# Attention score piece split, expert slot-list scatter pipelining with its semaphores, and expert weight prefetch order

A Trainium2 kernel in raw Bass, reviewed for correctness before it was run.

## The reference

~~~python
import math
import jax
import jax.numpy as jnp
from jax import lax
import numpy as np
D_MODEL = 1024
BATCH = 1
SEQ = 2048
DEPTH = 1
N_MIXERS = 2
N_DIFF_LAYERS = (DEPTH + N_MIXERS - 1) // N_MIXERS
N_RET_LAYERS = DEPTH // N_MIXERS
DIFF_HEADS = 8
DIFF_HEAD_DIM = D_MODEL // DIFF_HEADS // 2
DIFF_V_DIM = 2 * DIFF_HEAD_DIM
Q_BLOCK = 128
NUM_BUCKETS = 32
MAX_EXACT = NUM_BUCKETS // 2
MAX_DISTANCE = 128
RET_HEADS = 4
RET_QK_DIM = D_MODEL
RET_HEAD_DK = RET_QK_DIM // RET_HEADS
RET_V_DIM = 2 * D_MODEL
RET_HEAD_DV = RET_V_DIM // RET_HEADS
RET_CHUNK = 128
RET_IN_DIM = 2 * RET_QK_DIM + 2 * RET_V_DIM
N_GROUPS = 4
EXPERTS_PER_GROUP = 8
N_EXPERTS = N_GROUPS * EXPERTS_PER_GROUP
TOP_K_INNER = 2
EXPERT_FF = D_MODEL // 2
ROW_BLOCK = 128
RMS_EPS = 1e-6
SUBLN_EPS = 1e-5
kernel_name = "hybrid_diffattn_retnet_hmoe"
def rms_norm(x, g, eps=RMS_EPS):
    xf = x.astype(jnp.float32)
    y = xf * lax.rsqrt(jnp.mean(xf * xf, axis=-1, keepdims=True) + eps)
    return (y * g.astype(jnp.float32)).astype(x.dtype)
def t5_bucket(rel):
    n = jnp.maximum(rel, 0)
    is_small = n < MAX_EXACT
    nf = jnp.maximum(n, MAX_EXACT).astype(jnp.float32)
    large = MAX_EXACT + (jnp.log(nf / MAX_EXACT) / math.log(MAX_DISTANCE / MAX_EXACT)
                         * (NUM_BUCKETS - MAX_EXACT)).astype(jnp.int32)
    large = jnp.minimum(large, NUM_BUCKETS - 1)
    return jnp.where(is_small, n, large)
def diff_lambda_init(layer_idx):
    return 0.8 - 0.6 * math.exp(-0.3 * layer_idx)
def differential_attention(h, w_in, lam_qk, subln_g, w_out, rel_table, lambda_init):
    B, S, D = h.shape
    proj = h @ w_in
    q, k, v = jnp.split(proj, [D, 2 * D], axis=-1)
    q = q.reshape(B, S, DIFF_HEADS, 2, DIFF_HEAD_DIM).transpose(3, 0, 2, 1, 4)
    k = k.reshape(B, S, DIFF_HEADS, 2, DIFF_HEAD_DIM).transpose(3, 0, 2, 1, 4)
    v = v.reshape(B, S, DIFF_HEADS, DIFF_V_DIM).transpose(0, 2, 1, 3)
    lq = lam_qk.astype(jnp.float32)
    lam = (jnp.exp(jnp.sum(lq[0] * lq[1])) - jnp.exp(jnp.sum(lq[2] * lq[3]))
           + lambda_init)
    scale = DIFF_HEAD_DIM ** -0.5
    nb = S // Q_BLOCK
    qb = q.reshape(2, B, DIFF_HEADS, nb, Q_BLOCK, DIFF_HEAD_DIM).transpose(3, 0, 1, 2, 4, 5)
    kpos = jnp.arange(S)
    def block(args):
        qblk, bi = args
        qpos = bi * Q_BLOCK + jnp.arange(Q_BLOCK)
        rel = qpos[:, None] - kpos[None, :]
        bias = rel_table[t5_bucket(rel)].transpose(2, 0, 1).astype(jnp.float32)
        s = jnp.einsum('ibhqd,ibhkd->ibhqk', qblk, k).astype(jnp.float32) * scale + bias
        s = jnp.where(rel >= 0, s, -jnp.inf)
        p = jax.nn.softmax(s, axis=-1)
        a = p[0] - lam * p[1]
        return jnp.einsum('bhqk,bhkd->bhqd', a.astype(v.dtype), v)
    o = lax.map(block, (qb, jnp.arange(nb)))
    o = o.transpose(1, 0, 3, 2, 4).reshape(B, S, DIFF_HEADS, DIFF_V_DIM)
    o = rms_norm(o, subln_g, SUBLN_EPS) * (1.0 - lambda_init)
    return o.reshape(B, S, D) @ w_out
def rotate_every_two(x):
    x1 = x[..., ::2]
    x2 = x[..., 1::2]
    return jnp.stack((-x2, x1), axis=-1).reshape(x.shape)
def retention_chunkwise(q, k, v):
    B, H, S, DK = q.shape
    DV = v.shape[-1]
    C = RET_CHUNK
    N = S // C
    log_gamma = jnp.log(1.0 - 2.0 ** (-5.0 - jnp.arange(H, dtype=jnp.float32)))
    pos = jnp.arange(C, dtype=jnp.float32)
    dist = pos[:, None] - pos[None, :]
    inner_decay = jnp.where(dist[None] >= 0,
                            jnp.exp(jnp.maximum(dist, 0.0)[None] * log_gamma[:, None, None]),
                            0.0)
    q_decay = jnp.exp((pos + 1.0)[None] * log_gamma[:, None])
    k_decay = jnp.exp((C - 1.0 - pos)[None] * log_gamma[:, None])
    chunk_decay = jnp.exp(C * log_gamma)
    qc = q.reshape(B, H, N, C, DK)
    kc = k.reshape(B, H, N, C, DK)
    vc = v.reshape(B, H, N, C, DV)
    scores = jnp.einsum('bhncd,bhnmd->bhncm', qc, kc) * inner_decay[None, :, None]
    inner = jnp.einsum('bhncm,bhnmv->bhncv', scores, vc)
    def step(state, xs):
        qn, kn, vn = xs
        cross = jnp.einsum('bhcd,bhdv->bhcv', qn * q_decay[None, :, :, None], state)
        state = (state * chunk_decay[None, :, None, None]
                 + jnp.einsum('bhcd,bhcv->bhdv', kn * k_decay[None, :, :, None], vn))
        return state, cross
    xs = (qc.transpose(2, 0, 1, 3, 4), kc.transpose(2, 0, 1, 3, 4), vc.transpose(2, 0, 1, 3, 4))
    _, cross = lax.scan(step, jnp.zeros((B, H, DK, DV), jnp.float32), xs)
    cross = cross.transpose(1, 2, 0, 3, 4)
    return (inner + cross).reshape(B, H, S, DV)
def retention(h, w_in, w_out):
    B, S, D = h.shape
    proj = h @ w_in
    q, k, v, g = jnp.split(proj, [RET_QK_DIM, 2 * RET_QK_DIM, 2 * RET_QK_DIM + RET_V_DIM], axis=-1)
    q = q.reshape(B, S, RET_HEADS, RET_HEAD_DK).transpose(0, 2, 1, 3).astype(jnp.float32)
    k = k.reshape(B, S, RET_HEADS, RET_HEAD_DK).transpose(0, 2, 1, 3).astype(jnp.float32)
    k = k * (RET_HEAD_DK ** -0.5)
    v = v.reshape(B, S, RET_HEADS, RET_HEAD_DV).transpose(0, 2, 1, 3).astype(jnp.float32)
    angle = 1.0 / (10000.0 ** jnp.linspace(0.0, 1.0, RET_HEAD_DK // 2, dtype=jnp.float32))
    angle = jnp.repeat(angle, 2)
    phase = jnp.arange(S, dtype=jnp.float32)[:, None] * angle[None, :]
    sin, cos = jnp.sin(phase), jnp.cos(phase)
    q = q * cos + rotate_every_two(q) * sin
    k = k * cos + rotate_every_two(k) * sin
    o = retention_chunkwise(q, k, v)
    o = o * lax.rsqrt(jnp.mean(o * o, axis=-1, keepdims=True) + RMS_EPS)
    o = o.transpose(0, 2, 1, 3).reshape(B, S, RET_V_DIM).astype(h.dtype)
    o = jax.nn.silu(g) * o
    return o @ w_out
def hierarchical_moe(h, w_group, b_group, w_expert, b_expert, w_gate, w_up, w_down):
    B, S, D = h.shape
    T = B * S
    ht = h.reshape(T, D)
    tok = jnp.arange(T)
    g_probs = jax.nn.softmax((ht @ w_group + b_group).astype(jnp.float32), axis=-1)
    g_idx = jnp.argmax(g_probs, axis=-1)
    g_p = jnp.max(g_probs, axis=-1)
    e_logits = (ht @ w_expert + b_expert).astype(jnp.float32).reshape(T, N_GROUPS, EXPERTS_PER_GROUP)
    e_sel = e_logits[tok, g_idx]
    top_v, top_i = lax.top_k(e_sel, TOP_K_INNER)
    top_w = jax.nn.softmax(top_v, axis=-1) * g_p[:, None]
    expert_id = (g_idx[:, None] * EXPERTS_PER_GROUP + top_i).reshape(-1)
    weight = top_w.reshape(-1)
    token = jnp.repeat(tok, TOP_K_INNER)
    order = jnp.argsort(expert_id)
    s_e, s_tok, s_w = expert_id[order], token[order], weight[order]
    counts = jnp.zeros((N_EXPERTS,), jnp.int32).at[expert_id].add(1)
    padded = ((counts + ROW_BLOCK - 1) // ROW_BLOCK) * ROW_BLOCK
    pad_end = jnp.cumsum(padded)
    pad_start = pad_end - padded
    start = jnp.cumsum(counts) - counts
    n_assign = T * TOP_K_INNER
    dest = pad_start[s_e] + (jnp.arange(n_assign) - start[s_e])
    n_blocks = (n_assign + ROW_BLOCK - 1) // ROW_BLOCK + N_EXPERTS
    n_rows = n_blocks * ROW_BLOCK
    row_tok = jnp.zeros((n_rows,), jnp.int32).at[dest].set(s_tok.astype(jnp.int32))
    row_w = jnp.zeros((n_rows,), jnp.float32).at[dest].set(s_w)
    block_e = jnp.clip(jnp.searchsorted(pad_end, jnp.arange(n_blocks) * ROW_BLOCK, side='right'),
                       0, N_EXPERTS - 1)
    xr = ht[row_tok].reshape(n_blocks, ROW_BLOCK, D)
    def expert_block(args):
        xb, e = args
        return (jax.nn.silu(xb @ w_gate[e]) * (xb @ w_up[e])) @ w_down[e]
    yr = lax.map(expert_block, (xr, block_e)).reshape(n_rows, D)
    y = jnp.zeros((T, D), h.dtype).at[row_tok].add(yr * row_w[:, None].astype(h.dtype))
    return y.reshape(B, S, D)
def setup_inputs(seed: int = 0) -> dict:
    key = jax.random.key(seed)
    ks = jax.random.split(key, 20)
    def nrm(k, shape, scale):
        return jax.random.normal(k, shape, jnp.float32) * scale
    return {
        "x": nrm(ks[0], (BATCH, SEQ, D_MODEL), 1.0),
        "rel_bias_table": nrm(ks[1], (NUM_BUCKETS, DIFF_HEADS), 0.2),
        "norm_mix": 1.0 + nrm(ks[2], (DEPTH, D_MODEL), 0.01),
        "norm_ffn": 1.0 + nrm(ks[3], (DEPTH, D_MODEL), 0.01),
        "norm_final": 1.0 + nrm(ks[4], (D_MODEL,), 0.01),
        "diff_w_in": nrm(ks[5], (N_DIFF_LAYERS, D_MODEL, 3 * D_MODEL), D_MODEL ** -0.5),
        "diff_lambda_qk": nrm(ks[6], (N_DIFF_LAYERS, 4, DIFF_HEAD_DIM), 0.1),
        "diff_subln": 1.0 + nrm(ks[7], (N_DIFF_LAYERS, DIFF_V_DIM), 0.01),
        "diff_w_out": nrm(ks[8], (N_DIFF_LAYERS, D_MODEL, D_MODEL), D_MODEL ** -0.5),
        "ret_w_in": nrm(ks[9], (N_RET_LAYERS, D_MODEL, RET_IN_DIM), D_MODEL ** -0.5),
        "ret_w_out": nrm(ks[10], (N_RET_LAYERS, RET_V_DIM, D_MODEL), RET_V_DIM ** -0.5),
        "moe_w_group": nrm(ks[11], (DEPTH, D_MODEL, N_GROUPS), D_MODEL ** -0.5),
        "moe_b_group": nrm(ks[12], (DEPTH, N_GROUPS), 0.01),
        "moe_w_expert": nrm(ks[13], (DEPTH, D_MODEL, N_EXPERTS), D_MODEL ** -0.5),
        "moe_b_expert": nrm(ks[14], (DEPTH, N_EXPERTS), 0.01),
        "moe_w_gate": nrm(ks[15], (DEPTH, N_EXPERTS, D_MODEL, EXPERT_FF), D_MODEL ** -0.5),
        "moe_w_up": nrm(ks[16], (DEPTH, N_EXPERTS, D_MODEL, EXPERT_FF), D_MODEL ** -0.5),
        "moe_w_down": nrm(ks[17], (DEPTH, N_EXPERTS, EXPERT_FF, D_MODEL), EXPERT_FF ** -0.5),
    }
def reference(x, rel_bias_table, norm_mix, norm_ffn, norm_final, diff_w_in, diff_lambda_qk,
              diff_subln, diff_w_out, ret_w_in, ret_w_out, moe_w_group, moe_b_group,
              moe_w_expert, moe_b_expert, moe_w_gate, moe_w_up, moe_w_down):
    for i in range(DEPTH):
        hn = rms_norm(x, norm_mix[i])
        j = i // N_MIXERS
        if i % N_MIXERS == 0:
            mix = differential_attention(hn, diff_w_in[j], diff_lambda_qk[j], diff_subln[j],
                                         diff_w_out[j], rel_bias_table, diff_lambda_init(i))
        else:
            mix = retention(hn, ret_w_in[j], ret_w_out[j])
        x = x + mix
        x = x + hierarchical_moe(rms_norm(x, norm_ffn[i]), moe_w_group[i], moe_b_group[i],
                                 moe_w_expert[i], moe_b_expert[i], moe_w_gate[i],
                                 moe_w_up[i], moe_w_down[i])
    return rms_norm(x, norm_final)
_drawn_inputs = setup_inputs
def setup_inputs(seed=0):
    import zlib
    import numpy as np
    out = dict(_drawn_inputs(seed))
    spreads = {}
    factors = {'norm_mix': 3.012,
     'norm_ffn': 3.744,
     'norm_final': 5.755,
     'diff_subln': 3.761,
     'moe_b_group': 7.57,
     'moe_b_expert': 4.816}
    for name, (base, spread) in spreads.items():
        noise = np.random.default_rng([zlib.crc32(name.encode()), seed]).standard_normal(out[name].shape)
        drawn = base * np.exp(spread * noise) if base else spread * noise
        out[name] = jnp.asarray(drawn.astype(out[name].dtype))
    for name, factor in factors.items():
        out[name] = (out[name] * factor).astype(out[name].dtype)
    return out
~~~

## The kernel before

This version passed the check below.

Parts that the change does not touch are left out, as marked.

~~~python
from contextlib import ExitStack
import concourse.bass as bass
from concourse import mybir
F32 = mybir.dt.float32
F32R = mybir.dt.float32r
I32 = mybir.dt.int32
U32 = mybir.dt.uint32
ALU = mybir.AluOpType
ACT = mybir.ActivationFunctionType
AX = mybir.AxisListType
P = 128
SEQ = 2048
D = 1024
TILES = SEQ // P
KC = D // P
HEADS = 8
HALF = 64
NEG = -1e30
LOWEST = -3e38
LAMBDA_INIT = 0.8 - 0.6
POOL_NOT = 20
def gate(eng, sem, value, passed):
    eng.wait_ge(sem, value)
    eng.sem_inc(passed, 1)
def project(nc, io, keep, scratch, sem):
    GROUPS = SEQ // 512
    WB = 256
    QKB = 2 * D // WB
    VB = D // WB
    BLOCKS = QKB + VB
    x_rows = io["x"].rearrange("o (t p) d -> (o t) p d", p=P)
    w_rows = io["diff_w_in"].rearrange("o (c p) n -> p (o c) n", p=P)
    with ExitStack() as ctx:
        def sb(name, shape, dt=F32):
            return ctx.enter_context(nc.sbuf_tensor(name, shape, dt))
# ... lines 36 to 50 left out
        ps = ctx.enter_context(nc.psum_tensor("ps1", [P, 8, 512], F32))
# ... lines 52 to 64 left out
        BANKS = 8
        MEASURED = 6
        TURNED0, HN_LO0, NORMED0, INVERTED0, SQUARED0 = 4, 2, 1, 1, 1
        QK_FILLS = QKB * BANKS
        V_FILLS = VB * TILES
# ... lines 70 to 74 left out
        def _(sp):
# ... lines 76 to 78 left out
            for g in range(GROUPS):
# ... lines 80 to 82 left out
                for i in range(4):
                    if g >= 2:
                        sp.wait_ge(turned, (g - 2) * 4 + i + 1 + TURNED0)
                    sp.dma_start(x_tile(g, i), x_rows[g * 4 + i]).then_inc(x_in[g % 2 * 2 + i // 2], 16)
            sp.wait_ge(turned, 12 + TURNED0)
            sp.wait_ge(moved, 16)
# ... lines 89 to 129 left out
        def _(act):
            act.sem_inc(squared, 1)
            act.wait_ge(eps_set, 1)
            def measure(t):
                g, i = t // 4, t % 4
                act.wait_ge(x_in[g % 2 * 2 + i // 2], g // 2 * 32 + 32)
                act.wait_ge(squared, t + SQUARED0)
                nc.scalar.activation(ps[:, 6:8, :].rearrange("p a b -> p (a b)"), x_tile(g, i), ACT.Square,
# ... lines 138 to 165 left out
        def _(dve):
# ... lines 167 to 178 left out
            def scale(t):
# ... lines 180 to 186 left out
                nc.vector.scalar_tensor_tensor(out=x_tile(g, i), in0=x_tile(g, i), scalar=rstd[:, g % 2, i:i + 1],
                                               in1=g_row[:, :], op0=ALU.mult, op1=ALU.mult).then_inc(normed, 1)
            def split(b, slot, freed=None):
                dve.wait_ge(w_in, b * 16 + 16)
                if freed is not None:
                    dve.wait_ge(filled, freed + 1)
                nc.vector.tensor_copy(w_hi[:, slot], w_raw[:, :, :]).then_inc(w_hi_set, 1)
                dve.wait_ge(w_hi_set, b + 1)
                nc.vector.tensor_tensor(w_lo[:, slot], w_raw[:, :, :], w_hi[:, slot].bitcast(F32),
                                        ALU.subtract).then_inc(w_split, 1)
            def take(fill, dst, hi, src):
# ... lines 198 to 220 left out
        def _(pe):
# ... lines 222 to 236 left out
            TERMS = ((w_lo, hnT_hi), (w_hi, hnT_lo), (w_hi, hnT_hi))
# ... lines 238 to 267 left out
                                mm = pe.matmul(ps[:, n % 8, 0:WB], h[:, c, n * P:(n + 1) * P], w[:, half, c, :],
                                               start=k == 0, stop=k == 23)
                                k += 1
                        mm.then_inc(filled, 1)
def attend(nc, io, keep, scratch, sem):
    SCALE = HALF ** -0.5
    NEAR = 2 * P
    WIDE = 1024
    QUADS = (2, 0, 3, 1)
    LEAD = 72
    P0, P1 = 70 * 256, 24 * 256
    A_RING, V_LAG = 4, 2
    quads = [(h, j) for h in range(HEADS) for j in QUADS]
    rows = [(g, 4 * j + a) for g, (h, j) in enumerate(quads) for a in range(4)]
    pieces = []
    for r, (g, i) in enumerate(rows):
        w = (i + 1) * P
        for m in range(2):
            for k0, n in [(0, w)] if w <= WIDE else [(0, w - WIDE), (w - WIDE, WIDE)]:
                pieces.append((r, m, k0, n))
    units = [(g, k) for g, (h, j) in enumerate(quads) for k in range(4 * j + 4)]
    NG, NR, NC, NU = len(quads), len(rows), len(pieces), len(units)
    first_piece = [min(c for c in range(NC) if pieces[c][0] == r) for r in range(NR)]
    last_piece = [max(c for c in range(NC) if pieces[c][0] == r) for r in range(NR)]
    first_unit = [min(u for u in range(NU) if units[u][0] == g) for g in range(NG)]
    last_unit = [max(u for u in range(NU) if units[u][0] == g) for g in range(NG)]
    def tiles(u):
        g, k = units[u]
        return 4 - max(0, k - 4 * quads[g][1])
    BEGIN, END = -LEAD // 4, NU + 8
    slots, c, scored_cost, turned_cost = {}, 0, 0.0, 4 * BEGIN
    for n in range(BEGIN, END):
        start = c
        while c < NC and scored_cost < turned_cost + LEAD:
            scored_cost += pieces[c][3] / (2 * P)
            c += 1
        slots[n] = range(start, c)
        turned_cost += tiles(n) if 0 <= n < NU else 4
    slot_of = {c: n for n, cs in slots.items() for c in cs}
    def ring(capacity):
        at, live, offsets, frees, freed = 0, [], [], [], -1
        for r, (g, i) in enumerate(rows):
            w = (i + 1) * P
            if at + w > capacity:
                at = 0
            while any(o < at + w and at < o + n for _, o, n in live):
                freed = live.pop(0)[0]
            live.append((r, at, w))
            offsets.append(at)
            frees.append(freed)
            at += w
        return offsets, frees
# ... lines 320 to 341 left out
    with ExitStack() as ctx:
        def sb(name, shape, dt=F32):
            return ctx.enter_context(nc.sbuf_tensor(name, shape, dt))
        q_st = sb("q_st", [P, 2, 2, 2, 512], F32R)
        k_st = (keep["k0"], sb("k_st", [P, 2, SEQ], F32R))
        v_st = sb("v_st", [P, 2, TILES, P])
        near = sb("near", [P, 2, NEAR])
# ... lines 349 to 363 left out
        ps_s = ctx.enter_context(nc.psum_tensor("ps_s", [P, 2, WIDE], F32))
        ps_t = ctx.enter_context(nc.psum_tensor("ps_t", [P, 2, 512], F32))
        ps_o = ctx.enter_context(nc.psum_tensor("ps_o", [P, 2, 512], F32))
# ... lines 367 to 377 left out
        block = ctx.enter_context(nc.Block())
        def p0(r, k0, k1):
            return p0_ring[:, p0_at[r] + k0:p0_at[r] + k1]
        def p1(r, k0, k1):
            return p1_ring[:, p1_at[r] + k0:p1_at[r] + k1]
        def load_k(eng, h):
            for hl in range(2):
# ... lines 385 to 398 left out
        def _(sp):
# ... lines 400 to 409 left out
            for n in range(BEGIN, END):
                for g in range(2, NG):
                    if slot_of[last_piece[4 * (g - 2) + 3]] + 1 == n:
                        gate(sp, scored, last_piece[4 * (g - 2) + 3] + 1, passed)
                        load_q(sp, g)
                for h in range(2, HEADS):
                    if slot_of[last_piece[16 * (h - 2) + 15]] + 1 == n:
                        gate(sp, taken, last_piece[16 * (h - 2) + 15] + 1, passed)
                        load_k(sp, h)
                        load_near(sp, h)
                    if last_unit[4 * (h - 2) + 3] + V_LAG + 1 == n:
                        gate(sp, summed, last_unit[4 * (h - 2) + 3] + 1, passed)
                        load_v(sp, h)
                for g in range(NG):
                    if last_unit[g] + V_LAG + 4 == n:
                        h, j = quads[g]
                        gate(sp, o_set, g + 1, passed)
                        sp.dma_start(scratch["o"][j * 512:(j + 1) * 512, h * P:(h + 1) * P].rearrange("(a p) e -> p a e", a=4),
                                     o_sb[:, g % 2]).then_inc(o_out[g % 2], 16)
                if n == NU:
                    gate(sp, mixed, NR, passed)
                    sp.dma_start(keep["wo_raw"], io["diff_w_out"].rearrange("o (c p) n -> p (o c) n", p=P)
                                 [:, 0:KC // 2]).then_inc(wo_in, 16)
# ... lines 433 to 545 left out
        def _(pe):
            def score(c):
# ... lines 548 to 558 left out
                for j in range(0, n, 512):
                    e = min(512, n - j)
                    for hl in (1, 0):
                        mm = pe.matmul(ps_s[:, c % 2, j:j + e], q_st[:, g % 2, hl, m, a * P:(a + 1) * P],
                                       k_st[h % 2][:, m, k0 + j:k0 + j + e], start=hl == 1, stop=hl == 0)
                mm.then_inc(scored, 1)
            def ps_t_free(t):
                if t >= 2:
                    kind, x = turns[t - 2]
                    if kind == "T":
                        pe.wait_ge(t_out, x + 1)
                    else:
                        pe.wait_ge(o_set, x + 1)
            def turn(u):
# ... lines 573 to 610 left out
EXPERTS = 32
GROUPS_E = 4
PER_GROUP = EXPERTS // GROUPS_E
FF = 512
FC = FF // P
ROUTES = GROUPS_E + EXPERTS
SLOTS = EXPERTS * SEQ + P
BLOCKS_MAX = 2 * SEQ // P + EXPERTS
COLS = 8
GS, DS = 4, 2
GC, DC = KC // GS, FC // DS
# ... lines 622 to 627 left out
def mix_and_route(nc, io, keep, scratch, sem):
    with ExitStack() as ctx:
        def sb(name, shape, dt=F32):
            return ctx.enter_context(nc.sbuf_tensor(name, shape, dt))
# ... lines 632 to 664 left out
        junk = sb("junk", [P, 2, EXPERTS])
        slot_f, slot = sb("slot_f", [P, 2]), sb("slot", [P, 2, 2], I32)
        tok_f, tokw = sb("tok_f", [P, 1]), sb("tokw", [P, 2, 2, 2], I32)
        x5, e5 = sb("x5", [P, 2, 5]), sb("e5", [P, 2, 5])
# ... lines 669 to 671 left out
        ones, tri = sb("ones", [P, P]), sb("tri", [P, P])
        lanes, empty = sb("lanes", [P, SLOTS // P], I32), sb("empty", [P, SLOTS // P, 2], I32)
        cnt_i, nb_i = sb("cnt_i", [P, EXPERTS], I32), sb("nb_i", [P, EXPERTS], I32)
        nb, upto = sb("nb", [P, EXPERTS]), sb("upto", [P, EXPERTS])
# ... lines 676 to 678 left out
        ps_a = ctx.enter_context(nc.psum_tensor("ps_a", [P, D], F32))
        ps_b = ctx.enter_context(nc.psum_tensor("ps_b", [P, D], F32))
        ps_c = ctx.enter_context(nc.psum_tensor("ps_c", [P, D], F32))
        ps_d = ctx.enter_context(nc.psum_tensor("ps_d", [P, 512], F32))
        ps_e = ctx.enter_context(nc.psum_tensor("ps_e", [P, 512], F32))
        ident, start = keep["ident"], sb("start", [P, EXPERTS])
        s = lambda name: sem("c_" + name)
        wo_in = (sem("b_wo_in"), s("wo_in"))
        wo_hi_set, wo_split = s("wo_hi_set"), s("wo_split")
        o_in = [s("o_in0"), s("o_in1")]
        x_in = [s("x_in0"), s("x_in1")]
        const_in, made, gain_in, gain_set, index_set = (
            s("const_in"), s("made"), s("gain_in"), s("gain_set"), s("index_set"))
        squared, summed, rooted, inverted, normed = (s(n) for n in ("squared", "summed", "rooted", "inverted", "normed"))
        turned, oT_hi_set, oT_lo_set, projected, x2_set = (s(n) for n in ("turned", "oT_hi", "oT_lo", "projected", "x2"))
        squared2, rooted2, inverted2, h2_set = (s(n) for n in ("squared2", "rooted2", "inverted2", "h2"))
        x2_out, h2_out = [s("x2_out0"), s("x2_out1")], [s("h2_out0"), s("h2_out1")]
        turned2, h2T_set, routed, chosen, both_set = (s(n) for n in ("turned2", "h2T", "routed", "chosen", "both"))
        ranked, placed, slot_set, scattered, zeroed = (s(n) for n in ("ranked", "placed", "slot", "scattered", "zeroed"))
        freed, counted, tabled, tab_set = s("freed"), s("counted"), s("tabled"), s("tab_set")
        empty_set, weighed, exped = s("empty"), s("weighed"), s("exped")
        gu_in = [sem(f"d_gu_in{j}") for j in range(GS)]
        d_in = [sem(f"d_d_in{j}") for j in range(DS)]
        passed = sem("passed")
        x_rows = io["x"].rearrange("o (t p) d -> (o t) p d", p=P)
        TURNED0, OT_LO0, PROJECTED0, X2_0, H2T0, ROUTED0, BOTH0, SLOT0, SUMMED0 = 2, 1, 2, 1, 1, 1, 1, 1, 1
        OUT0, FREED0, ROOTED2_0 = 1, 2, 1
        DEEP = 5
        def steps(eng, step, after_first=None, before_loop=None):
            for n in range(DEEP):
                step(n, n % 2, n)
                if n == 0 and after_first:
                    after_first()
            if before_loop:
                before_loop()
            pairs = (TILES - 1 - DEEP) // 2
            with eng.Fori(0, pairs) as it:
                for j in range(2):
                    step(it * 2 + (DEEP + j), (DEEP + j) % 2, DEEP)
            for n in range(DEEP + 2 * pairs, TILES + DEEP):
                step(n, n % 2, n)
        def has(at, lag):
            return 0 <= at - lag < TILES
        def uses(t, q):
            return t * 8 - 8 * q if q else t * 8
        def tile_of(dram, t):
            return dram.rearrange("(t p) d -> t p d", p=P)[bass.ds(t, 1)].rearrange("o p d -> (o p) d")
        def route_sync(sp):
# ... lines 727 to 735 left out
            def step(n, par, at):
                if has(at, -1):
                    gate(sp, turned, n + TURNED0, passed)
                    sp.dma_start(o_t[:, 1 - par, :], tile_of(scratch["o"], n + 1)).then_inc(o_in[1 - par], 16)
                if has(at, 2):
                    t = n - 2
                    gate(sp, h2_set, t + 1, passed)
                    sp.dma_start(tile_of(scratch["x2"], t), x2[:, par, :]).then_inc(x2_out[par], 16)
                    sp.dma_start(tile_of(scratch["h2"], t), h2[:, par, :]).then_inc(h2_out[par], 16)
                if has(at, 0):
                    gate(sp, x2_out[par], uses(n, par) + OUT0, passed)
                    sp.dma_start(x2[:, par, :], x_rows[bass.ds(n, 1)].rearrange("o p d -> (o p) d")).then_inc(x_in[par], 16)
            steps(sp, step, before_loop=lambda: [load_gate_up(sp, io, keep["gu_raw"][:, 0], gu_in, 0, j) for j in range(GS)])
            gate(sp, projected, TILES + PROJECTED0, passed)
            for j in range(DS):
                sp.dma_start(keep["d_raw"][:, j, :, :], expert_rows(io["moe_w_down"], 0, j, DC)).then_inc(d_in[j], 16)
# ... lines 752 to 754 left out
            sp.dma_start(scratch["tab"], tabi[:, :]).then_inc(tab_set, 16)
            sp.wait_ge(tab_set, 17)
        def route_gpsimd(pool):
            pool.memset(empty[:, :, :], 0).then_inc(made, 1)
            pool.memset(ones[:, :], 1.0).then_inc(made, 1)
            pool.memset(one_e[:, :], 1.0).then_inc(made, 1)
            pool.memset(before[:, :], 0.0).then_inc(made, 1)
            pool.memset(lg[:, :], LOWEST).then_inc(made, 1)
            pool.memset(eps5[:, :], 1e-5).then_inc(made, 1)
            pool.memset(eps6[:, :], 1e-6).then_inc(made, 1)
            pool.iota(iota_e[:, :], pattern=[[1, EXPERTS]], base=0, channel_multiplier=0).then_inc(made, 1)
            pool.iota(iota_p[:, :], pattern=[[0, 1]], base=0, channel_multiplier=1).then_inc(made, 1)
            pool.iota(lanes[:, :], pattern=[[1, SLOTS // P]], base=0, channel_multiplier=SLOTS // P).then_inc(made, 1)
            pool.wait_ge(made, 10)
            pool.affine_select(out=tri[:, :], in_=ones[:, :], compare_op=ALU.is_gt, fill=0.0, base=0,
                               pattern=[[1, P]], channel_multiplier=-1).then_inc(made, 1)
            pool.wait_ge(empty_set, 1)
            pool.dma_start(scratch["slots"].rearrange("(p n) o -> p (n o)", p=P),
                           empty[:, :, :].rearrange("p n o -> p (n o)")).then_inc(zeroed, 16)
            pool.wait_ge(zeroed, 16)
            def step(n, par, at):
                if has(at, 5):
                    t, q = n - 5, 1 - par
                    gate(pool, slot_set, t + (1 + SLOT0), passed)
                    for k in range(2):
                        pool.indirect_dma_start(scratch["slots"], bass.IndirectOffsetOnAxis(ap=slot[:, q, k:k + 1], axis=0),
                                                tokw[:, q, k, :], None).then_inc(scattered, 16)
                    gate(pool, scattered, t * 32 + 32, passed)
                    pool.sem_inc(freed, 1)
            steps(pool, step)
            for k in range(2):
                pool.wait_ge(x2_out[k], 8 * TILES + OUT0)
                pool.wait_ge(h2_out[k], 8 * TILES + OUT0)
        def route_scalar(act):
            act.sem_inc(rooted2, ROOTED2_0)
            act.wait_ge(gain_set, 1)
            act.wait_ge(made, 10)
            def step(n, par, at):
                if has(at, 2):
                    t = n - 2
                    act.wait_ge(x2_set, t + (1 + X2_0))
                    act.wait_ge(rooted2, t + ROOTED2_0)
                    nc.scalar.activation(sq2[:, :], x2[:, par, :], ACT.Square, accum_out=ss2[:, :]).then_inc(squared2, 1)
                    act.wait_ge(squared2, t + 1)
                    nc.scalar.activation(rt2[:, :], ss2[:, :], ACT.Sqrt, bias=eps6[:, 0:1], scale=1.0 / D).then_inc(rooted2, 1)
                if has(at, 0):
                    act.wait_ge(o_in[par], uses(n, par) + 16)
                    act.wait_ge(summed, n + SUMMED0)
                    nc.scalar.activation(sq[:, :], o_t[:, par, :], ACT.Square).then_inc(squared, 1)
# ... lines 804 to 825 left out
        def route_vector(dve):
# ... lines 827 to 829 left out
            dve.sem_inc(both_set, BOTH0)
            dve.sem_inc(slot_set, SLOT0)
            dve.sem_inc(freed, FREED0)
            for k in range(2):
                dve.sem_inc(x2_out[k], OUT0)
                dve.sem_inc(h2_out[k], OUT0)
            dve.wait_ge(gain_in, 16)
            nc.vector.tensor_scalar(sub_gs[:, :], sub_g[:, :], 1.0 - LAMBDA_INIT, None, ALU.mult).then_inc(gain_set, 1)
            dve.wait_ge(made, 10)
            nc.vector.tensor_scalar(empty[:, :, 0], lanes[:, :], P - 1, SEQ, ALU.bitwise_and, ALU.bitwise_or
                                    ).then_inc(empty_set, 1)
            nc.vector.tensor_copy(iota_ef[:, :], iota_e[:, :]).then_inc(index_set, 1)
# ... lines 842 to 845 left out
            def chain(done, first):
                k = [0]
                def link(ins, alone=False):
                    k[0] += 1
                    ins.then_inc(done, 1)
                    if alone:
                        gate(dve, done, first + k[0], passed)
                    else:
                        dve.wait_ge(done, first + k[0])
                return link
            def step(n, par, at):
                if has(at, 2):
                    t = n - 2
                    dve.wait_ge(x_in[par], uses(t, par) + 16)
                    dve.wait_ge(projected, t + (1 + PROJECTED0))
                    nc.vector.tensor_tensor(x2[:, par, :], ps_b[:, :], x2[:, par, :], ALU.add).then_inc(x2_set, 1)
                    dve.wait_ge(rooted2, t + (1 + ROOTED2_0))
                    nc.vector.reciprocal(ri2[:, :], rt2[:, :]).then_inc(inverted2, 1)
                    dve.wait_ge(inverted2, t + 1)
                    dve.wait_ge(h2_out[par], uses(t, par) + OUT0)
                    nc.vector.scalar_tensor_tensor(out=h2[:, par, :], in0=x2[:, par, :], scalar=ri2[:, 0:1],
                                                   in1=g2_row[:, :], op0=ALU.mult, op1=ALU.mult).then_inc(h2_set, 1)
# ... lines 868 to 905 left out
                link(nc.vector.tensor_scalar(eid[:, q, :], ef[:, :], g8[:, 0:1], None, ALU.add))
                link(nc.vector.tensor_scalar(own[:, q, 0, :], iota_ef[:, :], eid[:, q, 0:1], None, ALU.is_equal))
                link(nc.vector.tensor_scalar(own[:, q, 1, :], iota_ef[:, :], eid[:, q, 1:2], None, ALU.is_equal))
                nc.vector.tensor_tensor(both[:, q, :], own[:, q, 0, :], own[:, q, 1, :], ALU.add).then_inc(both_set, 1)
            def place(t, q):
                link = chain(placed, t * 9)
                dve.wait_ge(ranked, t + 1)
                for j in range(2):
                    gate(dve, ranked, t + 1, passed)
                    link(nc.vector.tensor_tensor_reduce(junk[:, j, :], own[:, q, j, :], ps_e[:, 0:EXPERTS], 1.0, 0.0,
                                                        ALU.mult, ALU.add, rank[:, q, j:j + 1]))
                link(nc.vector.scalar_tensor_tensor(out=slot_f[:, :], in0=eid[:, q, :], scalar=float(SEQ),
                                                    in1=rank[:, q, :], op0=ALU.mult, op1=ALU.add))
                link(nc.vector.tensor_scalar(tok_f[:, 0:1], tok_f[:, 0:1], float(P), None, ALU.add))
                gate(dve, exped, t + 1, passed)
                link(nc.vector.tensor_reduce(e_sum[:, :], e5[:, q, 0:GROUPS_E], AX.X, ALU.add))
                link(nc.vector.scalar_tensor_tensor(out=den[:, :], in0=e5[:, q, 4:5], scalar=1.0, in1=e_sum[:, :],
                                                    op0=ALU.add, op1=ALU.mult))
                dve.wait_ge(freed, t + (FREED0 - 1))
                weight = tokw[:, q, :, 1].bitcast(F32)
                link(nc.vector.reciprocal(weight[:, 0:1], den[:, :]))
                link(nc.vector.tensor_tensor(weight[:, 1:2], weight[:, 0:1], e5[:, q, 4:5], ALU.mult))
                nc.vector.tensor_copy(tokw[:, q, :, 0], tok_f[:, 0:1].to_broadcast([P, 2]))
                link(nc.vector.tensor_tensor(before[:, :], before[:, :], both[:, q, :], ALU.add))
                nc.vector.tensor_copy(slot[:, q, :], slot_f[:, :]).then_inc(slot_set, 1)
            def split_low():
                for c in range(KC):
                    dve.wait_ge(wo_hi_set, c + 1)
                    nc.vector.tensor_tensor(wo_lo[:, c, :], wo_raw[2 * c // KC][:, c % (KC // 2), :], wo_hi[:, c, :].bitcast(F32),
                                            ALU.subtract).then_inc(wo_split, 1)
                dve.wait_ge(const_in, 16 * 5)
            steps(dve, step, after_first=split_low)
            link = chain(tabled, 0)
            dve.wait_ge(counted, 1)
            link(nc.vector.tensor_scalar(cnt_i[:, :], ps_e[:, 0:EXPERTS], float(P - 1), None, ALU.add))
            link(nc.vector.tensor_scalar(nb_i[:, :], cnt_i[:, :], P.bit_length() - 1, None, ALU.logical_shift_right))
            link(nc.vector.tensor_scalar(nb[:, :], nb_i[:, :], 1.0, None, ALU.max))
# ... lines 943 to 961 left out
        def route_tensor(pe):
# ... lines 963 to 985 left out
            def step(n, par, at):
# ... lines 987 to 1004 left out
                if at < TILES:
                    turn_h2(n, par, at)
                    route(n, at)
                else:
                    route(n, at)
                    turn_h2(n, par, at)
                if has(at, 4):
                    t, q = n - 4, par
                    pe.wait_ge(both_set, t + (1 + BOTH0))
                    pe.wait_ge(slot_set, t + SLOT0)
                    pe.matmul(ps_e[:, 0:EXPERTS], ones[:, :], before[:, :], start=True, stop=False)
                    pe.matmul(ps_e[:, 0:EXPERTS], tri[:, :], both[:, q, :], start=False, stop=True).then_inc(ranked, 1)
            def weights_in():
                pe.wait_ge(wo_split, KC)
                pe.wait_ge(const_in, 16 * 5)
            steps(pe, step, after_first=weights_in)
            pe.wait_ge(slot_set, TILES + SLOT0)
            pe.matmul(ps_e[:, 0:EXPERTS], ones[:, :], before[:, :], start=True, stop=True).then_inc(counted, 1)
    return route_sync, route_gpsimd, route_scalar, route_vector, route_tensor
def run_experts(nc, io, keep, scratch, sem, routing):
    with ExitStack() as ctx:
        def sb(name, shape, dt=F32):
            return ctx.enter_context(nc.sbuf_tensor(name, shape, dt, align_bytes=64))
        ctx.enter_context(nc.sbuf_tensor("gu_place", [P, 2, GS, GC, 2, FF], F32))
# ... lines 1029 to 1031 left out
        ctx.enter_context(nc.sbuf_tensor("d_place", [P, DS, DC, D], F32))
# ... lines 1033 to 1044 left out
        ps_x = ctx.enter_context(nc.psum_tensor("ps_x", [P, D], F32))
        ps_g = ctx.enter_context(nc.psum_tensor("ps_g", [P, 2, FF], F32))
        ps_h = ctx.enter_context(nc.psum_tensor("ps_h", [P, FF], F32))
        ps_y = ctx.enter_context(nc.psum_tensor("ps_y", [P, D], F32))
# ... lines 1049 to 1052 left out
        d_hi_set, d_split, d_ready, d_used = s("d_hi"), s("d_split"), s("d_ready"), s("d_used")
        table_in, listed_in, x_in, x_turned = s("table_in"), s("listed_in"), s("x_in"), s("x_turned")
        x_hi_set, x_lo_set, act_set, hid_set = s("x_hi"), s("x_lo"), s("act"), s("hid")
        h_turned, h_hi_set, h_lo_set, y_taken, y_out = s("h_turned"), s("h_hi"), s("h_lo"), s("y_taken"), s("y_out")
# ... lines 1057 to 1061 left out
        EARLY, LATE = range(GS // 4), range(GS // 4, GS)
        COL_EXPERT, COL_LIST, COL_NEXT, COL_FIRST, COL_BLOCKS, COL_HALF, COL_MOST = 0, 1, 2, 3, 4, 5, 7
# ... lines 1064 to 1066 left out
            return eng.value_load(table[0:1, bass.ds(b * COLS + column, 1)], min_val=least, max_val=most)
        def blocks_of(eng):
            eng.wait_ge(table_in, 16)
            return look(eng, 0, COL_BLOCKS, EXPERTS, BLOCKS_MAX - 1)
        @block.sync
        def _(sp):
            route_sync(sp)
            sp.dma_start(table[:, :], scratch["tab"].rearrange("(o p) c -> o (p c)", o=1)).then_inc(table_in, 16)
            def load_down(e):
                for j in range(DS):
                    gate(sp, d_split, e * DS + (j + 1), passed)
                    sp.dma_start(d_raw[:, j, :, :], expert_rows(io["moe_w_down"], e, j, DC)).then_inc(d_in[j], 16)
            def load_next(e):
                for j in range(GS):
                    gate(sp, gu_in[j], e * 32, passed)
                    if e >= 2:
                        gate(sp, gu_split, (e - 2) * GS + (GU_SPLIT0 + j + 1), passed)
                    load_gate_up(sp, io, gu_raw[:, e % 2], gu_in, e, j)
            for e in range(1, EXPERTS):
                if e + 1 < EXPERTS:
                    load_next(e + 1)
                load_down(e)
        @block.gpsimd
        def _(pool):
            route_gpsimd(pool)
            def load_x(b, at=None):
                if at is None:
                    at = look(pool, b, COL_LIST, 0, SLOTS - P)
                gate(pool, x_turned, b + X_TURNED0, passed)
                pool.dma_start(listed, scratch["slots"][bass.ds(at, P), :]).then_inc(listed_in, 16)
                gate(pool, listed_in, b * 16 + 16, passed)
                pool.indirect_dma_start(xg[:, :], None, scratch["h2"],
                                        bass.IndirectOffsetOnAxis(ap=listed[:, 0:1], axis=0)).then_inc(x_in, 16)
            def pass_on(count):
                pool.tensor_copy(lists[:, 0:4, 0], lists[:, 1:5, 0]).then_inc(held, 1)
                pool.tensor_copy(lists[:, 0:4, 1].bitcast(F32), lists[:, 1:5, 1].bitcast(F32)).then_inc(held, 1)
                gate(pool, held, count * 2 + 1, passed)
            def add_y(k):
                gate(pool, y_taken, k + Y_TAKEN0, passed)
                pool.indirect_dma_start(scratch["x2"], bass.IndirectOffsetOnAxis(ap=to_rows[:, 0:1], axis=0),
                                        y_sb[:, :], None, compute_op=ALU.add).then_inc(y_out, 16)
# ... lines 1108 to 1119 left out
            with pool.Fori(1, most) as b:
                load_x(b + 3)
                gate(pool, y_out, b * 16, passed)
                pass_on(b + 4)
                add_y(b + 1)
            for k in range(2):
                gate(pool, y_out, most * 16 + k * 16, passed)
                pass_on(most + (k + 4))
                add_y(most + (k + 1))
            gate(pool, y_out, most * 16 + 32, passed)
        @block.scalar
        def _(act):
            route_scalar(act)
            def gu_high(e, half, freed, slots):
                for j in slots:
                    if freed is not None:
                        act.wait_ge(gu_used, freed + (j + 1))
                    act.wait_ge(gu_in[j], e * 32 + 32)
                    nc.scalar.activation(gu_hi[:, j * GC:(j + 1) * GC], raw(half, j), ACT.Copy).then_inc(gu_hi_set, 1)
            def d_high(e, freed):
                for j in range(DS):
                    if freed is not None:
                        act.wait_ge(d_used, freed + (j + 1))
                    act.wait_ge(d_in[j], e * 16 + 16)
                    nc.scalar.activation(d_hi[:, j * DC:(j + 1) * DC, :], d_raw[:, j], ACT.Copy).then_inc(d_hi_set, 1)
# ... lines 1145 to 1232 left out
        def _(pe):
# ... lines 1234 to 1237 left out
            def turn_x(b):
                pe.wait_ge(x_in, b * 16 + 16)
                for c in range(KC):
                    mm = pe.transpose(ps_x[:, c * P:(c + 1) * P], xg[:, c * P:(c + 1) * P], ident[:, :])
# ... lines 1242 to 1285 left out
def finish(nc, io, keep, scratch, sem, out):
    with ExitStack() as ctx:
        def sb(name, shape, dt=F32):
            return ctx.enter_context(nc.sbuf_tensor(name, shape, dt))
# ... lines 1290 to 1296 left out
        GROUPS = (0, 1, 2, 2, 3, 3, 3, 3, 4, 4, 4, 4, 5, 5, 5, 5)
# ... lines 1298 to 1304 left out
        def _(sp):
            for t in range(TILES):
                sp.dma_start(acc[:, t, :], x2_rows[t]).then_inc(x_in[GROUPS[t]], 16)
                if t == 0:
                    sp.dma_start(g_row[:, :], io["norm_final"].rearrange("(o d) -> o d", o=1).to_broadcast([P, D])).then_inc(g_in, 16)
# ... lines 1310 to 1317 left out
        def _(act):
            act.wait_ge(eps_set, 1)
            for t in range(TILES):
                act.wait_ge(x_in[GROUPS[t]], 16 * GROUPS.count(GROUPS[t]))
                if t:
                    act.wait_ge(squared, t)
# ... lines 1324 to 1335 left out
def build(nc, io, out):
    with ExitStack() as ctx:
        sems = {}
        def sem(name):
            if name not in sems:
                sems[name] = ctx.enter_context(nc.semaphore(name))
            return sems[name]
        def sb(name, shape, dt=F32):
            return ctx.enter_context(nc.sbuf_tensor(name, shape, dt))
        keep = {"ident": sb("ident", [P, P]), "ident_set": sem("ident_set")}
        scratch = {
            "qk": nc.dram_tensor("qk", (2 * HEADS, 2, P, SEQ), F32).ap(),
            "v": nc.dram_tensor("v", (HEADS, TILES, P, P), F32).ap(),
            "z": nc.dram_tensor("z_rows", (HEADS, 3 * P), F32).ap(),
            "near": nc.dram_tensor("near_rows", (HEADS, P, 2 * P), F32).ap(),
            "o": nc.dram_tensor("o_rows", (SEQ, D), F32).ap(),
            "x2": nc.dram_tensor("x2_rows", (SEQ + P, D), F32).ap(),
            "h2": nc.dram_tensor("h2_rows", (SEQ + P, D), F32).ap(),
            "slots": nc.dram_tensor("slots", (SLOTS, 2), I32).ap(),
            "tab": nc.dram_tensor("tab", (P, COLS), I32).ap(),
        }
        ctx.enter_context(nc.sbuf_tensor("edge", [P, 24], F32, side="right"))
        p1 = ctx.enter_context(ExitStack())
        with nc.sbuf_tensor("w_raw", [P, KC, D // 4], F32, side="right") as w_raw:
            with nc.sbuf_tensor("stage", [P, 4, D], F32R, side="right") as stage:
                keep["w_raw"], keep["stage"] = w_raw, stage
        keep["p1_ring"] = p1.enter_context(nc.sbuf_tensor("p1_ring", [P, 24 * 256], F32, side="right"))
        with nc.sbuf_tensor("xt", [P, 4, D], F32, side="right") as xt:
            keep["xt"] = xt
        k0 = ctx.enter_context(ExitStack())
        keep["k0"] = k0.enter_context(nc.sbuf_tensor("k0", [P, 2, SEQ], F32R, side="right"))
# ... lines 1367 to 1370 left out
        with nc.sbuf_tensor("gu_raw", [P, 2, GS, GC, 2, FF], F32) as gu_raw:
            with nc.sbuf_tensor("gu_split_place", [P, 2, KC, 2, FF], F32):
                with nc.sbuf_tensor("d_raw", [P, DS, DC, D], F32) as d_raw:
                    keep["gu_raw"], keep["d_raw"] = gu_raw, d_raw
        with nc.sbuf_tensor("gu_first", [P, GS, GC, 2, FF], F32):
# ... lines 1376 to 1379 left out
_INS = ["x", "rel_bias_table", "norm_mix", "norm_ffn", "norm_final", "diff_w_in", "diff_lambda_qk", "diff_subln",
# ... lines 1381 to 1391 left out
def kernel(**inputs):
# ... lines 1393 to 1397 left out
    for name in _INS:
        a = np.ascontiguousarray(inputs[name])
        arrays["in_" + name] = a
        io[name] = nc.dram_tensor("in_" + name, a.shape, mybir.dt.from_np(a.dtype), kind="ExternalInput").ap()
    a = distance_buckets()
    arrays["in_bucket_of_distance"] = a
    io["bucket_of_distance"] = nc.dram_tensor("in_bucket_of_distance", a.shape, F32, kind="ExternalInput").ap()
    out = nc.dram_tensor("out", (1, SEQ, D), F32, kind="ExternalOutput").ap()
# ... lines 1406 to 1408 left out
~~~

## The change

The change balances the attention score pieces: a row wider than 1024 columns is now cut at a 512-column multiple, so no narrow first piece remains. The Pool engine no longer drains each pair of slot-list scatters before going on. It issues a tile's pair and then waits only for earlier tiles, with the clearing DMA counted on the same `scattered` semaphore as a base of 16, and `freed` shifted to match. The sync engine also holds back further expert weight loads until the first gathered block of tokens has arrived.

~~~diff
--- before.py
+++ after.py
@@ -282,9 +282,10 @@
     pieces = []
     for r, (g, i) in enumerate(rows):
         w = (i + 1) * P
         for m in range(2):
-            for k0, n in [(0, w)] if w <= WIDE else [(0, w - WIDE), (w - WIDE, WIDE)]:
+            head = WIDE // 2 if w <= 3 * WIDE // 2 else WIDE
+            for k0, n in [(0, w)] if w <= WIDE else [(0, head), (head, w - head)]:
                 pieces.append((r, m, k0, n))
     units = [(g, k) for g, (h, j) in enumerate(quads) for k in range(4 * j + 4)]
     NG, NR, NC, NU = len(quads), len(rows), len(pieces), len(units)
     first_piece = [min(c for c in range(NC) if pieces[c][0] == r) for r in range(NR)]
@@ -693,17 +694,17 @@
         turned, oT_hi_set, oT_lo_set, projected, x2_set = (s(n) for n in ("turned", "oT_hi", "oT_lo", "projected", "x2"))
         squared2, rooted2, inverted2, h2_set = (s(n) for n in ("squared2", "rooted2", "inverted2", "h2"))
         x2_out, h2_out = [s("x2_out0"), s("x2_out1")], [s("h2_out0"), s("h2_out1")]
         turned2, h2T_set, routed, chosen, both_set = (s(n) for n in ("turned2", "h2T", "routed", "chosen", "both"))
-        ranked, placed, slot_set, scattered, zeroed = (s(n) for n in ("ranked", "placed", "slot", "scattered", "zeroed"))
+        ranked, placed, slot_set, scattered = (s(n) for n in ("ranked", "placed", "slot", "scattered"))
         freed, counted, tabled, tab_set = s("freed"), s("counted"), s("tabled"), s("tab_set")
         empty_set, weighed, exped = s("empty"), s("weighed"), s("exped")
         gu_in = [sem(f"d_gu_in{j}") for j in range(GS)]
         d_in = [sem(f"d_d_in{j}") for j in range(DS)]
         passed = sem("passed")
         x_rows = io["x"].rearrange("o (t p) d -> (o t) p d", p=P)
         TURNED0, OT_LO0, PROJECTED0, X2_0, H2T0, ROUTED0, BOTH0, SLOT0, SUMMED0 = 2, 1, 2, 1, 1, 1, 1, 1, 1
-        OUT0, FREED0, ROOTED2_0 = 1, 2, 1
+        OUT0, FREED0, ROOTED2_0, SCATTERED0 = 1, 2, 1, 16
         DEEP = 5
         def steps(eng, step, after_first=None, before_loop=None):
             for n in range(DEEP):
                 step(n, n % 2, n)
@@ -769,20 +770,21 @@
             pool.affine_select(out=tri[:, :], in_=ones[:, :], compare_op=ALU.is_gt, fill=0.0, base=0,
                                pattern=[[1, P]], channel_multiplier=-1).then_inc(made, 1)
             pool.wait_ge(empty_set, 1)
             pool.dma_start(scratch["slots"].rearrange("(p n) o -> p (n o)", p=P),
-                           empty[:, :, :].rearrange("p n o -> p (n o)")).then_inc(zeroed, 16)
-            pool.wait_ge(zeroed, 16)
+                           empty[:, :, :].rearrange("p n o -> p (n o)")).then_inc(scattered, SCATTERED0)
+            pool.wait_ge(scattered, SCATTERED0)
             def step(n, par, at):
                 if has(at, 5):
                     t, q = n - 5, 1 - par
                     gate(pool, slot_set, t + (1 + SLOT0), passed)
                     for k in range(2):
                         pool.indirect_dma_start(scratch["slots"], bass.IndirectOffsetOnAxis(ap=slot[:, q, k:k + 1], axis=0),
                                                 tokw[:, q, k, :], None).then_inc(scattered, 16)
-                    gate(pool, scattered, t * 32 + 32, passed)
+                    gate(pool, scattered, t * 32 + SCATTERED0, passed)
                     pool.sem_inc(freed, 1)
             steps(pool, step)
+            pool.wait_ge(scattered, TILES * 32 + SCATTERED0)
             for k in range(2):
                 pool.wait_ge(x2_out[k], 8 * TILES + OUT0)
                 pool.wait_ge(h2_out[k], 8 * TILES + OUT0)
         def route_scalar(act):
@@ -920,9 +922,9 @@
                 gate(dve, exped, t + 1, passed)
                 link(nc.vector.tensor_reduce(e_sum[:, :], e5[:, q, 0:GROUPS_E], AX.X, ALU.add))
                 link(nc.vector.scalar_tensor_tensor(out=den[:, :], in0=e5[:, q, 4:5], scalar=1.0, in1=e_sum[:, :],
                                                     op0=ALU.add, op1=ALU.mult))
-                dve.wait_ge(freed, t + (FREED0 - 1))
+                dve.wait_ge(freed, t + FREED0)
                 weight = tokw[:, q, :, 1].bitcast(F32)
                 link(nc.vector.reciprocal(weight[:, 0:1], den[:, :]))
                 link(nc.vector.tensor_tensor(weight[:, 1:2], weight[:, 0:1], e5[:, q, 4:5], ALU.mult))
                 nc.vector.tensor_copy(tokw[:, q, :, 0], tok_f[:, 0:1].to_broadcast([P, 2]))
@@ -1081,8 +1083,9 @@
                     gate(sp, gu_in[j], e * 32, passed)
                     if e >= 2:
                         gate(sp, gu_split, (e - 2) * GS + (GU_SPLIT0 + j + 1), passed)
                     load_gate_up(sp, io, gu_raw[:, e % 2], gu_in, e, j)
+            gate(sp, x_in, 16, passed)
             for e in range(1, EXPERTS):
                 if e + 1 < EXPERTS:
                     load_next(e + 1)
                 load_down(e)
~~~

## The check

The check is the build for the chip, then a run in the instruction-level simulator with its race detector on. The run must end, and the outputs must be finite and agree with the reference within bounds. The ways it can end:

A. it passes
B. a data race: two accesses to the same memory (SBUF, PSUM or DRAM) that nothing orders, a PSUM bank conflict among them
C. a semaphore race: a wait that different increments can meet, or an increment or clear that is not ordered with a wait and can change what the wait sees
D. deadlock or hang: instructions wait on each other for ever, whether the build finds the cycle, the simulator stops, or the run times out
E. NaN or inf turns up in an output or on the way
F. wrong values: finite, but they differ from the reference by more than the check allows
G. a read of memory that was never written or still holds another tile's data, or an access out of bounds
H. the build refuses the kernel: no space, an operand or instruction that the hardware rules do not allow, or a check of the builder such as low-precision accumulation
I. the chip stops the program with an error

## The review, before the run

**Score pieces.** For w = 1152..1536 the cut is (0,512),(512,w-512). For w = 1664..2048 it is (0,1024),(1024,w-1024). The second piece is 640 to 1024 columns, so it fits the two banks of `ps_s[:, c % 2]` and still contains the 256 `near` columns. Matmul chunks start at multiples of 512, so no output crosses a bank.

Row widths are unchanged, so both ring layouts are unchanged. A piece's slot depends on the cost before it. Each row's first piece therefore keeps its slot, and inner pieces move later by at most 1.5 cost units. The largest quad costs 58 and `LEAD` is 72, so `turn` keeps its margin. The last rows of the quads (w = 512, 1024, 1536, 2048) keep the same last piece, so the sync engine's `slot_of[last_piece[...]] + 1 == n` points do not move. Part of the code that consumes pieces is not shown. It must be generic in `k0` and `n`, which is a small risk.

**`gate(sp, x_in, 16, passed)`.** The first gather on Pool needs the slot list and `h2`. The table load is already issued, and expert 0's weights were loaded inside `route_sync`. Pool does not need the held-back loads, so there is no cycle. `xg` is a single buffer, so later gathers follow `x_turned`. The first 16 can then come only from the first gather, provided the hidden `X_TURNED0` matches that single buffer.

**`freed`.** It starts at 2, and Pool adds one per step. `place(t)` now waits for t+2, which is Pool's step t-1. That step needs only `place(t-1)` and earlier scatters, so there is no deadlock. It is meant to certify that the scatters of tile t-2 have finished reading `tokw[:, q]` and `slot[:, q]` before they are rewritten. That holds only if Pool's own wait proves it.

**`scattered`, the place that deserves the least trust.** The clearing DMA gives 16 and is fully awaited. Step t then issues two indirect DMAs of +16 each and runs `gate(pool, scattered, t * 32 + SCATTERED0, passed)`.

- Step 0 issues two and waits for 16, which has already been reached. Both may still be in flight.
- Step 1 issues two more and waits for 48. Only 16 is guaranteed, and four DMAs, worth 64, are outstanding on one semaphore. The missing 32 can come from tile 0's pair, from tile 1's pair, or from a mixture.
- Every later step repeats this, since its predecessor did not drain its own pair.

The old wait, `t * 32 + 32`, was the sum of everything issued, so only one set of increments could meet it. The Trainium skill's DMA page says that DMAs through one queue are not ordered in completion. It also says that two in flight on one semaphore can satisfy the earlier one's wait, and it asks for one semaphore per in-flight slot.

The rest of the kernel shown here keeps each wait to one set of increments. `o_in`, `x2_out` and `h2_out` are split by parity. `finish` groups its loads and waits for each full group. `gate(sp, gu_in[j], e * 32, passed)` drains a semaphore before new DMAs use it, although the target buffer is the other half. The new scatter wait is the one visible exception.

The consequence is real: `freed` may release `tokw` and `slot` to the Vector engine while tile t-2's scatter is still reading them. The race detector should object to the ambiguous wait first. The data race on `tokw` would be the secondary report. If the detector treats one Pool queue as first-in first-out, the version would pass.

**Tail.** `pool.wait_ge(scattered, TILES * 32 + SCATTERED0)` is 528, equal to 16 + 16·32. The final count is exact and orders all scatters before the slot list is read. Slots are distinct per assignment, so scatters of neighbouring tiles do not overlap in DRAM.

**Numerics.** Only the partition of the row maxima changes, which is negligible.

Chances: A 20%, B 9%, C 61%, D 4%, E 1%, F 3%, G 1%, H 1%, I 0%.

Forecast: C

## The result

The version failed with a semaphore race.

~~~text
SemaphoreRace: Pool (I-12244) waits for semaphore $195 c_scattered >= 48, which can be met by Pool (I-12216) (incremented it to 32), Pool (I-12219) (incremented it to 48) and also by Pool (I-12233) (incremented it to 64), Pool (I-12236) (incremented it to 80): on hardware the wait may pass after either.
~~~

## The repair

A later version passed the same check. Against the failing version:

~~~diff
--- before.py
+++ after.py
@@ -689,19 +689,20 @@
         o_in = [s("o_in0"), s("o_in1")]
         x_in = [s("x_in0"), s("x_in1")]
         const_in, made, gain_in, gain_set, index_set = (
             s("const_in"), s("made"), s("gain_in"), s("gain_set"), s("index_set"))
         squared, summed, rooted, inverted, normed = (s(n) for n in ("squared", "summed", "rooted", "inverted", "normed"))
         turned, oT_hi_set, oT_lo_set, projected, x2_set = (s(n) for n in ("turned", "oT_hi", "oT_lo", "projected", "x2"))
         squared2, rooted2, inverted2, h2_set = (s(n) for n in ("squared2", "rooted2", "inverted2", "h2"))
         x2_out, h2_out = [s("x2_out0"), s("x2_out1")], [s("h2_out0"), s("h2_out1")]
         turned2, h2T_set, routed, chosen, both_set = (s(n) for n in ("turned2", "h2T", "routed", "chosen", "both"))
-        ranked, placed, slot_set, scattered = (s(n) for n in ("ranked", "placed", "slot", "scattered"))
+        ranked, placed, slot_set = (s(n) for n in ("ranked", "placed", "slot"))
+        scattered = [s("scattered0"), s("scattered1")]
         freed, counted, tabled, tab_set = s("freed"), s("counted"), s("tabled"), s("tab_set")
         empty_set, weighed, exped = s("empty"), s("weighed"), s("exped")
         gu_in = [sem(f"d_gu_in{j}") for j in range(GS)]
         d_in = [sem(f"d_d_in{j}") for j in range(DS)]
         passed = sem("passed")
         x_rows = io["x"].rearrange("o (t p) d -> (o t) p d", p=P)
         TURNED0, OT_LO0, PROJECTED0, X2_0, H2T0, ROUTED0, BOTH0, SLOT0, SUMMED0 = 2, 1, 2, 1, 1, 1, 1, 1, 1
         OUT0, FREED0, ROOTED2_0, SCATTERED0 = 1, 2, 1, 16
         DEEP = 5
@@ -765,31 +766,31 @@
             pool.memset(eps6[:, :], 1e-6).then_inc(made, 1)
             pool.iota(iota_e[:, :], pattern=[[1, EXPERTS]], base=0, channel_multiplier=0).then_inc(made, 1)
             pool.iota(iota_p[:, :], pattern=[[0, 1]], base=0, channel_multiplier=1).then_inc(made, 1)
             pool.iota(lanes[:, :], pattern=[[1, SLOTS // P]], base=0, channel_multiplier=SLOTS // P).then_inc(made, 1)
             pool.wait_ge(made, 10)
             pool.affine_select(out=tri[:, :], in_=ones[:, :], compare_op=ALU.is_gt, fill=0.0, base=0,
                                pattern=[[1, P]], channel_multiplier=-1).then_inc(made, 1)
             pool.wait_ge(empty_set, 1)
             pool.dma_start(scratch["slots"].rearrange("(p n) o -> p (n o)", p=P),
-                           empty[:, :, :].rearrange("p n o -> p (n o)")).then_inc(scattered, SCATTERED0)
-            pool.wait_ge(scattered, SCATTERED0)
+                           empty[:, :, :].rearrange("p n o -> p (n o)")).then_inc(scattered[1], SCATTERED0)
+            pool.wait_ge(scattered[1], SCATTERED0)
             def step(n, par, at):
                 if has(at, 5):
                     t, q = n - 5, 1 - par
                     gate(pool, slot_set, t + (1 + SLOT0), passed)
                     for k in range(2):
                         pool.indirect_dma_start(scratch["slots"], bass.IndirectOffsetOnAxis(ap=slot[:, q, k:k + 1], axis=0),
-                                                tokw[:, q, k, :], None).then_inc(scattered, 16)
-                    gate(pool, scattered, t * 32 + SCATTERED0, passed)
+                                                tokw[:, q, k, :], None).then_inc(scattered[q], 16)
+                    gate(pool, scattered[1 - q], t * 16 + SCATTERED0, passed)
                     pool.sem_inc(freed, 1)
             steps(pool, step)
-            pool.wait_ge(scattered, TILES * 32 + SCATTERED0)
+            pool.wait_ge(scattered[1], TILES * 16 + SCATTERED0)
             for k in range(2):
                 pool.wait_ge(x2_out[k], 8 * TILES + OUT0)
                 pool.wait_ge(h2_out[k], 8 * TILES + OUT0)
         def route_scalar(act):
             act.sem_inc(rooted2, ROOTED2_0)
             act.wait_ge(gain_set, 1)
             act.wait_ge(made, 10)
             def step(n, par, at):
                 if has(at, 2):
~~~

## Why

**The fault.** The two scatters of a tile and the two of the next tile count on one semaphore, and Pool waits for a value below everything it has issued. The lines are `tokw[:, q, k, :], None).then_inc(scattered, 16)` and `gate(pool, scattered, t * 32 + SCATTERED0, passed)`.

**The arithmetic.**

- `steps` runs n = 0 to 4 first. `has(at, 5)` is false there, so Pool scatters nothing.
- In the first trip of the `Fori`, j = 0 gives n = 5 and t = 0, and j = 1 gives n = 6 and t = 1.
- The clearing DMA has already raised `scattered` to 16, and `pool.wait_ge(scattered, SCATTERED0)` has waited for it.
- At t = 0 Pool issues two scatters, worth 16 to 48, and waits for 0 * 32 + 16 = 16. That value is already there, so both scatters may still be in flight.
- At t = 1 Pool issues two more, worth 48 to 80, and waits for 1 * 32 + 16 = 48.

These are the numbers in the message. The wait is `c_scattered >= 48`. The increments to 32 and 48 are tile 0's pair, and those to 64 and 80 are tile 1's. Only 16 is certain when the wait starts, and 64 more is outstanding. Any 32 of it can satisfy the wait, so passing does not prove that tile 0's pair has landed.

In the version before the change, the wait was `t * 32 + 32` on a semaphore holding only scatters. That is the full sum issued, so only one set of increments could reach it. The change lowered the wait by one tile relative to what had been issued, to let one pair overlap the next step, and kept a single counter.

**The repair.** `scattered = [s("scattered0"), s("scattered1")]`, `.then_inc(scattered[q], 16)` and `gate(pool, scattered[1 - q], t * 16 + SCATTERED0, passed)` remove the fault. Even tiles count on `scattered[0]`, odd tiles on `scattered[1]`, and the clear gives `scattered[1]` its 16.

- t = 0 waits for 16 on `scattered[1]`, which is the clear alone.
- t = 1 waits for 32 on `scattered[0]`, which is tile 0's pair and all that was issued there.
- t = 2 waits for 48 on `scattered[1]`, which is 16 plus tile 1's pair.
- t = 15 waits for 256 on `scattered[0]`, which is eight tiles of 32.

Each wait now asks for the full sum issued on its semaphore, and the next scatters on that semaphore come only in the following step, after the wait. The closing wait, `TILES * 16 + SCATTERED0`, is 272 = 16 + 8 * 32 on `scattered[1]`. Step 15 has already drained `scattered[0]`.

This is a cure. One tile's scatters still overlap the next step, and the increment of `freed` at step t now does certify that tile t-1's pair is done. `place(t)` with `freed` at t + 2 therefore knows that tile t-2, the last user of the same half of `tokw` and `slot`, is finished.

The repair leaves the new score pieces, `gate(sp, x_in, 16, passed)` and `dve.wait_ge(freed, t + FREED0)` unchanged, and it passed. They did not cause the failure. Counting the clear on a scatter semaphore also survives, because the clear is fully awaited.

**Not settled.** The failing run shows one message. Whether the detector would also have reported a data race on `tokw` or `slot` is not shown. Going back to a wait for everything issued, `t * 32 + 48` here, should also remove the ambiguity but gives up the overlap; not run.

## On a chip

It could do harm. The Trainium skill's "DMA: Bandwidth & Descriptors" page says that nothing orders DMAs across the 16 engines and that two DMAs in flight on one semaphore can satisfy the earlier one's wait early, with stale data observed on trn2. By the code, Pool would then raise `freed` too soon and the Vector engine could rewrite `tokw` and `slot` under a running scatter, corrupting token or weight entries in the slot list; no chip run of this kernel is shown.

## The review in hindsight

The review forecast C and named the cause. The deciding step was to compare each wait with the sum already issued: "Only 16 is guaranteed, and four DMAs, worth 64, are outstanding on one semaphore." That is the arithmetic of the tool's message, down to the wait for 48 and the two pairs that can meet it.

It also set the old wait, equal to everything issued, beside the new one, and pointed to the split by parity in `o_in`, `x2_out` and `h2_out`, which is the form the repair took. Its reservation on this point, that the detector might treat a Pool queue as first-in first-out, was answered by the run: it does not. The score pieces and the `x_in` gate, which it judged safe, are unchanged in the repaired version that passed. The closing wait, whose count it found exact, was rewritten there only to suit the split semaphores.

## What to carry to other kernels

When a change lets one more DMA stay in flight, recount every wait on its semaphore: a wait that asks for less than all that can have been issued on that semaphore by then does not tell which DMAs have landed, unless that value had already been settled, by an earlier wait or an explicit drain that covers those DMAs, as with the 16 at t = 0. A wait for "all but the newest" on a shared counter, where the older DMAs have not been awaited before, can be met by the newest, even when all the DMAs come from one queue. Give each in-flight slot its own semaphore, and check for each one that its next DMA is issued only after the wait for the last.
